# A change to a kernel

A Trainium2 kernel in raw Bass. Each change is traced through the code before it is run; then its result is given, and at the end why.

## The inputs

From the reference program:

~~~python
D_MODEL = 2048
BATCH = 1
SEQ = 256
DEPTH = 2
N_MIXERS = 2
N_RET_LAYERS = (DEPTH + 1) // 2
N_POOL_LAYERS = DEPTH // 2
EPS = 1e-6
N_RET_HEADS = 8
RET_QK_DIM = D_MODEL
RET_V_DIM = 2 * D_MODEL
RET_HEAD_QK = RET_QK_DIM // N_RET_HEADS
RET_HEAD_V = RET_V_DIM // N_RET_HEADS
RET_GATE_DIM = RET_V_DIM
RET_IN_COLS = 2 * RET_QK_DIM + RET_V_DIM + RET_GATE_DIM
RET_CHUNK = 128
ROPE_BASE = 10000.0
POOL_WIDTH = 2 * D_MODEL
POOL_WINDOWS = (2, 4, 8, 16)
POOL_GROUPS = len(POOL_WINDOWS)
POOL_GROUP_DIM = POOL_WIDTH // POOL_GROUPS
DEPTH_2 = 1
Q_BLOCK = 128
ROPE_THETA = 10000.0
NORM_EPS = 1e-6
MLA_HEADS = 8
MLA_NOPE_DIM = 128
MLA_ROPE_DIM = 64
MLA_V_DIM = 128
MLA_Q_LORA = 512
MLA_KV_LORA = 256
MLA_OUT = MLA_HEADS * MLA_V_DIM
DIFF_HEADS = 4
DIFF_HEAD_DIM = 128
DIFF_V_DIM = 2 * DIFF_HEAD_DIM
DIFF_W = DIFF_HEADS * 2 * DIFF_HEAD_DIM
DIFF_OUT = DIFF_HEADS * DIFF_V_DIM
MIX_WIDTH = MLA_OUT + DIFF_OUT
IN_WIDTH = sum(IN_SPLITS)
MEM_TOKENS = 256
X_HEADS = 4
def setup_inputs(seed=0):
    out = dict(first_inputs(seed))
    for name, value in second_inputs(seed + 1).items():
        if name != "x":
            out[name + "_2"] = value
    return out
def setup_inputs(seed=0):
    import zlib
    import numpy as np
    out = dict(_drawn_inputs(seed))
    spreads = {}
    factors = {'pool_b_grp': 5.028,
     'g_mix_2': 3.021,
     'g_q_lat_2': 8.0,
     'g_kv_lat_2': 8.0,
     'lambda_k1_2': 8.0,
     'g_diff_sub_2': 4.928,
     'g_xattn_2': 8.0,
     'g_mem_2': 8.0,
     'g_ffn_2': 4.295,
     'g_final_2': 2.738}
    for name, (base, spread) in spreads.items():
        noise = np.random.default_rng([zlib.crc32(name.encode()), seed]).standard_normal(out[name].shape)
        drawn = base * np.exp(spread * noise) if base else spread * noise
        out[name] = __import__('jax').numpy.asarray(drawn.astype(out[name].dtype))
    for name, factor in factors.items():
        out[name] = (out[name] * factor).astype(out[name].dtype)
    return out
~~~

## The kernel

This version passes the check below. Parts that the changes do not touch are left out, as marked.

~~~python
import math
from contextlib import ExitStack
import concourse.bass as bass
from concourse import mybir
import numpy as np
F32 = mybir.dt.float32
F32R = mybir.dt.float32r
I32 = mybir.dt.int32
ACT = mybir.ActivationFunctionType
ALU = mybir.AluOpType
AXX = mybir.AxisListType.X
P = 128
SEQ = 256
TT = SEQ // P
D = 2048
KT = D // P
NB = 512
UK = 4
RAW = 4
HS = 4
LS = 4
# ... lines 22 to 24 left out
RET_HEADS, RET_DK, RET_DV = 8, 256, 512
RET_PAIRS = RET_HEADS // 2
# ... lines 27 to 37 left out
G_RET, G_GN, G_POOL, G_PS, G_FN = 0, 16, 48, 64, 96
# ... lines 39 to 45 left out
class Pos:
    def __init__(self, at, i=None, step=0):
        self.at, self.i, self.step = at, i, step
    def __add__(self, n):
        return Pos(self.at + n, self.i, self.step)
    def __sub__(self, n):
        return Pos(self.at - n, self.i, self.step)
    def __mod__(self, m):
        assert self.step % m == 0
        return self.at % m
    def __floordiv__(self, m):
        assert self.step % m == 0
        return Pos(self.at // m, self.i, self.step // m)
    def value(self, times=1, plus=0):
        v = self.at * times + plus
        return v if self.i is None else self.i * (self.step * times) + v
class Steps:
    def __init__(self, eng, sem):
        self.eng, self.sem, self.pos = eng, sem, Pos(0)
# ... lines 65 to 70 left out
        self.top, self.step = self.pos.at, step
# ... lines 72 to 76 left out
def build(nc, x, ret_w_in, ret_w_out, pool_w_in, pool_w_grp, pool_b_grp, pool_w_out, final_norm, mem, positions,
# ... lines 78 to 80 left out
    with ExitStack() as ctx:
        def sb(name, shape, dt=F32):
            return ctx.enter_context(nc.sbuf_tensor(name, shape, dt))
        def sem(name):
            return ctx.enter_context(nc.semaphore(name))
# ... lines 86 to 89 left out
        raw = sb("raw", [P, RAW, 2, 2, NB])
        hi = sb("hi", [P, HS, 2, NB], F32R)
        lo = sb("lo", [P, LS, 2, NB], F32R)
        X = sb("X", [P, TT, D])
        xh, xl = stage(("xh", [P, KT, SEQ], F32R), ("xl", [P, KT, SEQ], F32R))
# ... lines 95 to 98 left out
        xT, = stage(("xT", [P, KT, SEQ]))
        ah = sb("ah", [P, 8, SEQ], F32R)
# ... lines 101 to 107 left out
        gain1 = sb("gain1", [P, P])
# ... lines 109 to 122 left out
        RS = stat[:, 12:14]
# ... lines 124 to 148 left out
        rqn, rkn, rtmp, rqT, rkT, rv, rz, rg, dec, rcs, qblk = stage(
# ... lines 150 to 154 left out
        def landed(tile):
# ... lines 156 to 160 left out
        rgT = [landing(tile[:, :, :]) for tile in (rqn, rkn)]
# ... lines 162 to 195 left out
        across = [nc.dram_tensor(f"across{n}", (TT * P, 4, 4 * BK), F32).ap() for n in range(2)]
        def bank(name):
            return ctx.enter_context(nc.psum_tensor(name, [P, NB], F32))
        pair = [[bank(f"job{p}{t}") for t in range(TT)] for p in range(2)]
        gbank = [bank(f"group{n}") for n in range(2)]
        abank = [bank(f"att{n}") for n in range(2)]
        raw_landed = [sem(f"raw_landed{n}") for n in range(RAW)]
        hi_ready, lo_ready, half_used = sem("hi_ready"), sem("lo_ready"), sem("half_used")
        drained = [sem("drained0"), sem("drained1")]
        group_filled, group_hi, group_done = sem("group_filled"), sem("group_hi"), sem("group_done")
        att_filled, att_read = sem("att_filled"), sem("att_read")
        ident_in = sem("ident_in")
        u_landed, m_mixed, m_high, m_low = sem("u_landed"), sem("m_mixed"), sem("m_high"), sem("m_low")
        t_blocked, t_out, t_in, t_high, t_low = sem("t_blocked"), sem("t_out"), sem("t_in"), sem("t_high"), sem("t_low")
        xt_high, xt_low, rk_ready, dq_ready = sem("xt_high"), sem("xt_low"), sem("rk_ready"), sem("dq_ready")
        mem_in, x_in = ([sem(f"{n}_in{c}") for c in range(4)] for n in ("mem", "x"))
# ... lines 212 to 218 stand in the diff
        dec_in, bb_in, cnt_in, fn_in, gf_in = sem("dec_in"), sem("bb_in"), sem("cnt_in"), sem("fn_in"), sem("gf_in")
        rsk_ready, dve_step = sem("rsk_ready"), sem("dve_step")
        squares, inverse, rms_ready, rs_both = sem("squares"), sem("inverse"), sem("rms_ready"), sem("rs_both")
        gn_inverse, gn_ready, gates = sem("gn_inverse"), sem("gn_ready"), sem("gates")
        lam_sums, lam_exp = sem("lam_sums"), sem("lam_exp")
        rope_arg, rope_ready, roped, w_roped, m_roped = (
            sem("rope_arg"), sem("rope_ready"), sem("roped"), sem("w_roped"), sem("m_roped"))
        maxes, probs, o_scaled = sem("maxes"), sem("probs"), sem("o_scaled")
        x_renewed, out_ready, stored = sem("x_renewed"), [sem("out_ready0"), sem("out_ready1")], sem("stored")
        ctx.enter_context(nc.allow_non_contiguous_dma(reason="positions are small"))
        block = ctx.enter_context(nc.Block())
        RU, RJ, RG, RA = 0, 0, 0, 0
# ... lines 231 to 259 left out
        XLG, XLQ = XQ_G + 2, OUT3_Q
        OUT4_U, OUT4_J, OUT4_G, OUT4_Q = XU + 12, XJ + 3, XLG + 6, XLQ + 2
        FU, FJ, FG, FQ = OUT4_U + 4, OUT4_J + 4, OUT4_G + 2, OUT4_Q + 2
        TR, TP = 0, 2 * RET_PAIRS
# ... lines 264 to 268 left out
        DOWN_U, DOWN_J = FU - 4 + 12 * FC, FJ - 4 + 6 * FC
# ... lines 270 to 280 left out
        def ret_turned(i, n):
            return 4 * i + n
# ... lines 283 to 292 left out
        def wait_job(eng, U_end):
            eng.wait_ge(half_used, U_end.value(2))
        def half_bank(c):
            return pair[(DOWN_J + c) % 2][c // 2]
        def wait_drained(eng, J):
            eng.wait_ge(drained[J % 2], (J // 2).value(plus=1))
        @block.sync
        def _(sp):
            def load(U, src, k=UK, n=NB):
                if not (U.i is None and U.at < RAW):
                    sp.wait_ge(lo_ready, U.value(2, -2 * RAW + 2))
                dst = raw[:, U % RAW].rearrange("p a b n -> p (a b) n")
                if n > NB:
                    dst = raw[:, U % RAW].rearrange("p a b n -> p a (b n)")
                sp.dma_start(dst[:, 0:k, 0:n], src).then_inc(raw_landed[U % RAW], 16)
            def rows(w, k0, col, n=NB, k=UK):
                return w[bass.ds(k0, k * P), bass.ds(col, n)].rearrange("(k p) n -> p k n", p=P)
            w_ret, w_ro, w_pi, w_po = ret_w_in[0], ret_w_out[0], pool_w_in[0], pool_w_out[0]
# ... lines 311 to 319 stand in the diff
                if u == 0:
                    for c in range(4):
                        sp.dma_start(*columns(X, x, c)).then_inc(x_in[c], 16)
                elif u == 1:
                    for n, table in enumerate((ret_cos, ret_sin)):
                        sp.dma_start(rcs[:, n], table.rearrange("(t p) c -> p t c", p=P)).then_inc(rcs_in, 16)
                    sp.dma_start(ident[:, :], identity).then_inc(ident_in, 16)
                    decay_of(0)
                elif u == 2:
                    sp.dma_start(gain2[:, 0:G_DF + 2], gains_b).then_inc(gains2_in, 16)
                else:
                    for n, v in enumerate((lambda_q1, lambda_k1, lambda_q2, lambda_k2)):
# ... lines 332 to 354 stand in the diff
                U = U + 8
                for c in range(2):
                    for j in range(2):
                        for u in range(4):
                            load(U + (8 * c + 4 * j + u), rows(w_ret, 512 * u, h * 1024 + (2 * D + 2 * D * c + NB * j)))
                U = U + 16
                if not first:
                    for j in range(4):
                        for u in range(2):
                            load(U + (2 * j + u), rows(w_ro, h * 1024 + (512 * u - 1024), NB * j))
# ... lines 365 to 369 left out
            def pool_turn(i):
                U, J, _, _ = pool_at(i)
                first, g = i == 0, i
                for c in range(2):
# ... lines 374 to 376 left out
                    if c == 0:
                        wait_drained(sp, J - (5 if i > 1 else 1))
                        if first:
                            sp.dma_start(cnt[:, :, :], counts.broadcast_to([P, POOL_GROUPS, PAD])).then_inc(cnt_in, 16)
                        sp.dma_start(bb[:, :], pool_b_grp[0, bass.ds(g, 1), :].broadcast_to([P, POOL_GW])).then_inc(bb_in, 16)
# ... lines 382 to 392 left out
            sp.dma_start(fnb, final_norm.rearrange("(a n) -> a n", a=1).broadcast_to([P, D])).then_inc(fn_in, 16)
# ... lines 394 to 407 left out
            sp.wait_ge(group_filled, DO_G[3] + 1)
            sp.wait_ge(t_out, 16 * (NQ + 1))
            sp.dma_start(memT[:, :, :], mem_turned).then_inc(memT_in, 16)
            for c in range(4):
                sp.dma_start(*columns(memn, mem, c)).then_inc(mem_in[c], 16)
# ... lines 413 to 419 left out
            def ffn_turn(i, n):
                U = ffn_at(None if n == 0 else i)[0]
                c = 0 if n == 0 else i
                if n == 0:
                    for u in range(4):
                        load(U + 2 * u, rows(w_gate[0], 512 * u, 0))
                        load(U + (2 * u + 1), rows(w_up[0], 512 * u, 0))
                        if u == 1:
                            sp.wait_ge(half_used, 2 * FU)
                            sp.dma_start(gfb[:, :], g_final.rearrange("(a n) -> a n", a=1).broadcast_to([P, D])).then_inc(gf_in, 16)
# ... lines 430 to 447 left out
            for t in range(TT):
                for n in range(4):
                    c = (0, 1, 2, 3)[n] if t == 0 else (0, 1, 3, 2)[n]
                    cols = slice(NB * c, NB * (c + 1))
                    if t == 1 and c in (1, 2):
                        sp.wait_ge(out_ready[1], c)
                    else:
                        sp.wait_ge(out_ready[0], (c + 1) if t == 0 else (5 if c == 0 else 6))
                    sp.dma_start(out_v[:, t, cols], X[:, t, cols]).then_inc(stored, 16)
            sp.wait_ge(stored, 16 * 4 * TT)
# ... lines 458 to 491 left out
        @block.scalar
        def _(act):
            counted = Steps(act, squares)
            def sum_of_squares(src, n, to):
                if counted.pos.at:
# ... lines 497 to 509 stand in the diff
                    act.activation(hi[:, (U.at * 2 + h) % HS, :, 0:n], src, ACT.Copy).then_inc(hi_ready, 1)
            def group_split(G, dst, k, gain=None, col=0):
                act.wait_ge(group_filled, G.value(plus=1))
                b = gbank[G % 2]
                if gain is None:
                    act.activation(dst[:, k:k + 2, :], b[:, :].rearrange("p (k s) -> p k s", k=2),
                                   ACT.Copy).then_inc(group_hi, 1)
                else:
                    act.activation(dst[:, k, :], b[:, 0:SEQ], ACT.Copy, scale=gain[:, col:col + 1])
                    act.activation(dst[:, k + 1, :], b[:, SEQ:2 * SEQ], ACT.Copy,
                                   scale=gain[:, col + 1:col + 2]).then_inc(group_hi, 1)
            def turned_high(n, turned, dst, k0):
                act.wait_ge(t_in, 64 * (n + 1))
                for k in range(4):
                    ins = act.activation(tokens_of(dst, k0 + k), rows_of(turned)[:, k], ACT.Copy,
                                         scale=gain_cur[:, k0 + k:k0 + k + 1])
                ins.then_inc(t_high, 1)
# ... lines 527 to 534 left out
            def copy_across(n, dst, turned, ready):
                act.wait_ge(t_in, 64 * (n + 1))
                act.activation(dst.rearrange("p k (b c) -> p k b c", c=BK), rows_of(turned), ACT.Copy).then_inc(ready, 1)
            def drain(J, U_end, dst, scale, func=ACT.Copy, n=NB):
                wait_job(act, U_end)
                for t in range(TT):
                    ins = act.activation(dst(t), pair[J % 2][t][:, 0:n], func, scale=scale[:, t:t + 1])
                ins.then_inc(drained[J % 2], 1)
# ... lines 543 to 545 left out
            def root(dst, src, n):
                act.wait_ge(inverse, n)
                act.activation(dst, src, ACT.Sqrt).then_inc(rms_ready, 1)
# ... lines 549 to 553 left out
            def turn_tail(U, G, gain, col, units, ahead, m=None):
                for n in range(4 * units + 4):
                    if n >= ahead:
                        split_hi(U + n)
                    for c in range(4):
                        if n - 1 == turned_behind(c, units, m is not None):
                            if m is not None and c < 3:
                                x_across(m, c, gain, col)
                            else:
                                turn_two(G - (0 if m is None else 6), c, gain, col)
            def given_high(src, dst, k0, gain, col, done, part=range(4)):
                for k in part:
                    ins = act.activation(dst[:, k0 % dst.shape[1] + k, :], src[:, k0 + k, :], ACT.Copy,
                                         scale=gain[:, col + k0 + k:col + k0 + k + 1])
                    if k % 2:
                        ins.then_inc(done, 1)
# ... lines 570 to 583 stand in the diff
                    square(X, c)
                root(RS, MS, 1)
                act.wait_ge(rms_ready, 1)
                act.activation(RSK, RS, ACT.Copy, scale=RET_DK ** -0.5).then_inc(rsk_ready, 1)
                act.wait_ge(rsk_ready, 1)
            def ret_turn(i):
                U, J, _ = ret_at(i)
                first, last = i == 0, i == RET_PAIRS - 1
                def gate_job(U_end, J):
                    drain(J, U_end, lambda t: rz[:, 1, t, :], RS, ACT.Silu)
                if not first:
                    split_hi(U)
                    split_hi(U + 1)
                    if i == 1:
                        gate_job(U, J - 1)
                    split_hi(U + 2)
# ... lines 600 to 618 stand in the diff
                        drain(J, U, lambda t: rkn[:, t, :], RSK)
                U, J = U + 4, J + 1
                for u in range(4):
# ... lines 622 to 628 stand in the diff
                    act.wait_ge(rope_arg, 1)
                    act.activation(cos2[:, :, :], arg[:, 0], ACT.Sin)
                    act.activation(sin2[:, :, :], arg[:, 1], ACT.Sin).then_inc(rope_ready, 1)
                for u in range(4):
                    split_hi(U + u)
                    if u == 1:
                        drain(J, U, lambda t: rv[:, 1, t, :], RS)
# ... lines 636 to 639 left out
                for u in range(4):
                    split_hi(U + u)
                    if u == 1:
                        drain(J, U, lambda t: rz[:, 0, t, :], RS, ACT.Silu)
# ... lines 644 to 661 left out
            def pad_group(i, c):
# ... lines 663 to 666 left out
                act.activation(upad[:, :, PAD:].rearrange("p k (b c) -> p k b c", c=BK), rows_of(unT[c]),
                               ACT.Copy).then_inc(u_landed, 1)
            def mixed_high(i, c):
                act.wait_ge(m_mixed, 2 * i + c + 1)
                act.activation(mh[:, 4 * c:4 * c + 4, :], mixed_of(i)[:, :, PAD:], ACT.Copy).then_inc(m_high, 1)
            def pool_turn(i):
# ... lines 673 to 679 left out
                for u in range(4):
                    split_hi(U + u)
                    if u == 1:
                        drain(J, U, lambda t: un[:, 0, t, :], RS)
# ... lines 684 to 686 left out
                for u in range(4):
                    split_hi(U + u)
                    if u == 1:
                        drain(J, U, lambda t: un[:, 1, t, :], RS)
                        pad_group(i, 0)
                U, J = U + 4, J + 1
                for u in range(4):
                    split_hi(U + u)
                    if u == 1:
                        drain(J, U, lambda t: pz[:, 0, t, :], RS, ACT.Silu)
# ... lines 697 to 699 left out
                for j in range(2):
# ... lines 701 to 704 left out
                    if j == 0:
                        drain(J, U, lambda t: pz[:, 1, t, :], RS, ACT.Silu)
# ... lines 707 to 928 left out
        def _(dve):
            steps = Steps(dve, dve_step)
            def then(ins):
                steps.mark(ins)
                steps.wait()
            def split_lo(U, n=NB, halves=(0, 1), across=False, back=LS):
                for h in halves:
                    dve.wait_ge(hi_ready, U.value(2, h + 1))
                    if not (U.i is None and U.at * 2 + h < LS):
                        dve.wait_ge(half_used, U.value(2, h - back + 1))
                    src = raw[:, U % RAW, :, h, :] if across else raw[:, U % RAW, h, :, 0:n]
                    dve.tensor_tensor(lo[:, (U.at * 2 + h) % LS, :, 0:n], src,
                                      hi[:, (U.at * 2 + h) % HS, :, 0:n].bitcast(F32), ALU.subtract).then_inc(lo_ready, 1)
            def group_low(G, Q, dst, high, k, gain=None, col=0):
                dve.wait_ge(group_hi, Q.value(plus=1))
                b = gbank[G % 2]
                if gain is None:
                    dve.tensor_tensor(dst[:, k:k + 2, :], b[:, :].rearrange("p (k s) -> p k s", k=2),
                                      high[:, k:k + 2, :].bitcast(F32), ALU.subtract).then_inc(group_done, 1)
# ... lines 948 to 956 left out
            def turned_low(n, turned, dst, high, k0):
# ... lines 958 to 962 left out
                ins.then_inc(t_low, 1)
# ... lines 964 to 972 left out
            def blocks(n, blk, src):
                if n:
                    dve.wait_ge(t_out, 16 * n)
                for t in range(TT):
                    ins = dve.transpose(blk[:, t].rearrange("p q (k c) -> p k q c", c=BK),
                                        src[:, t].rearrange("p (k q c) -> p k q c", q=4, c=BK))
                ins.then_inc(t_blocked, 1)
# ... lines 980 to 994 left out
            def turn_tail(U, J, G, Q, gain, col, units, ahead, crossed=0, m=None):
                for n in range(4 * units + 4):
# ... lines 997 to 1005 left out
                    for c in range(4):
                        if n - 1 == turned_behind(c, units, m is not None):
                            if m is not None and c < 3:
                                x_crossed(m, c, gain, col)
                            else:
                                skipped = 0 if m is None else 6
                                turn_two(G - skipped, Q - skipped, c, gain, col)
            def given_low(src, dst, high, k0, gain, col, ready, done, part=range(4)):
                for k in part:
                    if k % 2 == 0:
                        dve.wait_ge(ready, (k0 + k) // 2 + 1)
                    at = k0 % dst.shape[1] + k
                    ins = dve.scalar_tensor_tensor(dst[:, at, :], src[:, k0 + k, :],
                                                   gain[:, col + k0 + k:col + k0 + k + 1],
                                                   high[:, at, :].bitcast(F32), ALU.mult, ALU.subtract)
                    if k % 2:
# ... lines 1022 to 1033 stand in the diff
                dve.tensor_scalar(gain_df[:, :], gain2[:, G_DF:G_DF + 2], 1.0 - LAMBDA_INIT, None, ALU.mult)
                dve.wait_ge(tab_in, 16 * 6)
                then(dve.tensor_copy(POSF, posi[:, :]))
                for t in range(TT):
                    ins = dve.tensor_scalar(ang[:, t, :], invb[:, :], POSF[:, t:t + 1], None, ALU.mult)
                then(ins)
            def sine_argument(n, part, shift):
                then(dve.tensor_scalar(turns[:, n], ang[:, :, :], 1.0 / TWO_PI, part, ALU.mult, ALU.add))
                then(dve.tensor_scalar(turns[:, n], turns[:, n], ROUND, None, ALU.add))
                then(dve.tensor_scalar(turns[:, n], turns[:, n], -ROUND, None, ALU.add))
                then(dve.scalar_tensor_tensor(arg[:, n], turns[:, n], -PI_A, ang[:, :, :], ALU.mult, ALU.add))
                then(dve.scalar_tensor_tensor(arg[:, n], turns[:, n], -PI_B, arg[:, n], ALU.mult, ALU.add))
                then(dve.scalar_tensor_tensor(arg[:, n], turns[:, n], -PI_C, arg[:, n], ALU.mult, ALU.add))
                then(dve.tensor_scalar(arg[:, n], arg[:, n], shift, PI_SAFE, ALU.add, ALU.min))
                return dve.tensor_scalar(arg[:, n], arg[:, n], -PI_SAFE, None, ALU.max)
# ... lines 1049 to 1057 left out
            def rope_tile(qn_, t):
                if t:
                    steps.wait()
                v = qn_[:, t, :].rearrange("p (h a c) -> p h a c", h=2, a=2)
                m = rtmp[:, :, :].rearrange("p n (h a c) -> p n h a c", h=2, a=2)
                for n in range(2):
                    cs = rcs[:, n, t, :].unsqueeze(1).broadcast_to([P, 4, P])
                    ins = dve.tensor_tensor(rtmp[:, n, :].rearrange("p (a c) -> p a c", c=P),
                                            qn_[:, t, :].rearrange("p (a c) -> p a c", c=P), cs, ALU.mult)
                then(ins)
                dve.tensor_tensor(v[:, :, 0], m[:, 0, :, 0], m[:, 1, :, 1], ALU.subtract)
                ins = dve.tensor_tensor(v[:, :, 1], m[:, 0, :, 1], m[:, 1, :, 0], ALU.add)
                if t:
# ... lines 1071 to 1076 stand in the diff
                                                   rz[:, hd, t, :], ALU.mult, ALU.mult)
                ins.then_inc(gates, 1)
            def turn_gated(i, hd):
                dve.wait_ge(gates, 2 * i + hd + 1)
                blocks(ret_turned(i, 2 + hd), rblk, rg[:, hd])
            def head_out(hd, A):
# ... lines 1083 to 1093 left out
                for t in range(TT):
                    dve.tensor_scalar(rg[:, hd, t, :], b[t][:, :], MV[:, hd, t, 0:1], None, ALU.subtract).then_inc(att_read, 1)
            def ret_turn(i):
                U, J, A = ret_at(i)
                first, last = i == 0, i == RET_PAIRS - 1
                if not first:
# ... lines 1100 to 1108 left out
                    else:
                        accumulate(J - 1, U, 3)
                    split_lo(U + 2)
                    if i == 1:
                        turn_gated(0, 1)
# ... lines 1114 to 1152 stand in the diff
                    lambda_sums()
                U, J = U + 4, J + 1
                split_lo(U)
                dve.wait_ge(dec_in, 16 * (i + 1))
                for hd in range(2):
                    dve.wait_ge(att_filled, (A + hd).value(plus=1))
                    b = abank[(A + hd) % 2]
                    dve.tensor_tensor(sT[:, hd, 0:SEQ], b[:, 0:SEQ], dec[:, hd, :], ALU.mult)
                    dve.tensor_tensor(sT[:, hd, SEQ:3 * P], b[:, SEQ:3 * P], dec[:, hd, 0:P], ALU.mult).then_inc(att_read, 1)
# ... lines 1162 to 1208 left out
            def window(i, c, s):
# ... lines 1210 to 1213 left out
                src, to, shift = (upad if s == 0 else (wsum, wmix)[(s - 1) % 2]), (wsum, wmix)[s % 2], 1 << s
                then(dve.tensor_tensor(to[:, :, PAD:], src[:, :, PAD:], src[:, :, PAD - shift:PAD + SEQ - shift], ALU.add))
            def mix(i, c):
# ... lines 1217 to 1221 left out
                dve.tensor_tensor(to[:, :, near], to[:, :, near], upad[:, :, near], ALU.subtract).then_inc(m_mixed, 1)
            def mixed_low(i, c):
                dve.wait_ge(m_high, 2 * i + c + 1)
                dve.tensor_tensor(ml[:, 4 * c:4 * c + 4, :], mixed_of(i)[:, :, PAD:],
                                  mh[:, 4 * c:4 * c + 4, :].bitcast(F32), ALU.subtract).then_inc(m_low, 1)
# ... lines 1227 to 1333 left out
            def rope_block(j, t):
# ... lines 1335 to 1338 left out
                src = wn[:, j % 2].rearrange("p t (n c) -> p t n c", n=4)
# ... lines 1340 to 1632 left out
            dve.tensor_tensor(xs, xs, gfb[:, 2 * NB:3 * NB], ALU.mult).then_inc(x_renewed, 1)
# ... lines 1634 to 1637 left out
            dve.tensor_scalar(xs, xs, RS[:, 1:2], None, ALU.mult).then_inc(out_ready[0], 1)
            norm_half(1, 3)
        @block.tensor
        def _(pe):
            def unit(U, J, oh, ol, k0, start=False, stop=False, n=NB, groups=None, filled=group_done, halves=(0, 1)):
                if start and not (J.i is None and J.at < 2):
                    pe.wait_ge(drained[J % 2], (J // 2).value())
                for h in halves:
                    if groups is not None:
                        pe.wait_ge(filled, (groups[h] if isinstance(groups, tuple) else groups + h).value(plus=1))
                    H = U.at * 2 + h
                    first, last = start and h == halves[0], stop and h == halves[-1]
                    pe.wait_ge(hi_ready, U.value(2, h + 1))
                    for k in range(2):
                        for t in range(TT):
                            kt, ts = k0 + 2 * h + k, slice(P * t, P * (t + 1))
                            o, w = pair[J % 2][t][:, 0:n], hi[:, H % HS, k, 0:n]
                            pe.matmul(o, oh[:, kt, ts], w, start=first and k == 0, stop=False)
                            pe.matmul(o, ol[:, kt, ts], w, start=False, stop=False)
                    pe.wait_ge(lo_ready, U.value(2, h + 1))
                    for k in range(2):
                        for t in range(TT):
                            kt, ts = k0 + 2 * h + k, slice(P * t, P * (t + 1))
                            ins = pe.matmul(pair[J % 2][t][:, 0:n], oh[:, kt, ts], lo[:, H % LS, k, 0:n],
                                            start=False, stop=last and k == 1)
                    ins.then_inc(half_used, 1)
# ... lines 1664 to 1692 left out
                                    start=kk == 0, stop=kk == 1)
                ins.then_inc(att_filled, 1)
            def values(A, hd):
                att_free(A)
                pe.matmul(abank[A % 2][:, :], sT[:, hd, 0:P], rv[:, hd, 0, :], start=True, stop=True).then_inc(att_filled, 1)
                A = A + 1
# ... lines 1699 to 1714 stand in the diff
                    U, J = U + 4, J + 1
                pe.wait_ge(t_in, 64 * (ret_turned(i, 0) + 1))
                pe.wait_ge(rk_ready, i + 1)
                scores(A, 0)
                scores(A + 1, 1)
                JV = J
                for j in range(2):
                    for u in range(4):
                        unit(U + u, J, xh, xl, 4 * u, start=u == 0, stop=u == 3)
# ... lines 1724 to 1729 left out
                if not first:
                    for j in range(4):
                        for u in range(2):
                            if j == 0:
                                pe.wait_ge(t_low, TR + 2 * i - 1 + u)
# ... lines 1735 to 1737 left out
            def out_and_turn(U, J, G, units, oh=ah, ol=al, k0=0, awaited=lambda j, u: None, behind=lambda n: None,
                             order=None, turned=None, crossing=False):
                order = order or [(j, u) for j in range(4) for u in range(units)]
                for n, (j, u) in enumerate(order):
                    if turned is not None and j == 0:
                        pe.wait_ge(t_low, turned - 1 + u)
                    unit(U + n, J + j, oh, ol, k0 + 4 * u, start=u == 0, stop=u == units - 1, groups=awaited(j, u))
# ... lines 1745 to 1754 left out
            def first_job_crossed(U, J, G, JD, m):
                for u in range(4):
                    unit(U + u, J, xh, xl, 4 * u, start=u == 0, stop=u == 3, groups=G if u == 3 else Pos(6 * m + 2 * u),
                         filled=group_done if u == 3 else xt_low)
# ... lines 1759 to 1763 left out
            def pool_turn(i):
# ... lines 1765 to 1785 left out
                if not first:
                    for j in range(4):
                        for u in range(2):
                            if j == 0:
                                pe.wait_ge(t_low, TP + 2 * i - 1 + u)
# ... lines 1791 to 1951 left out
            for u in range(4):
                unit(Pos(XQU + u), Pos(XJ + 1), xh, xl, 4 * u, start=u == 0, stop=u == 3,
                     groups=Pos(12 + 2 * u), filled=xt_low)
# ... lines 1955 to 1980 left out
            for j in range(4):
                unit(Pos(OUT4_U + j), Pos(OUT4_J + j), ah, al, 0, start=True, stop=True,
                     groups=Pos(XLG + 4) if j == 0 else None)
# ... lines 1984 to 2008 left out
            def half_unit(t, c):
                U, ts, o = DOWN_U + c, slice(P * t, P * (t + 1)), half_bank(c)[:, :]
# ... lines 2011 to 2047 left out
def shape_constants():
    import numpy as np
    f = np.float32
    half = RET_DK // 2
# ... lines 2052 to 2082 left out
~~~

## The check

Each version is built for the chip and then run in the instruction-level simulator with its race detector on. The run must end, and the outputs must be finite and agree with the reference within bounds. A version can fail by a data race, a semaphore race, a deadlock, NaN or inf, wrong values, a read of memory that it has not written, or a refusal by the build. The simulator fills memory that was never written with NaN and refuses most reads of bytes that still belong to an earlier tile.

## Change 1, to the kernel above

~~~diff
--- before.py
+++ after.py
@@ -212,7 +212,9 @@
         xT_in, memT_in = [sem(f"xT_in{c}") for c in range(5)], sem("memT_in")
         cleared = sem("cleared")
         x_high, x_low, mem_high, mem_low = sem("x_high"), sem("x_low"), sem("mem_high"), sem("mem_low")
-        raw_first = sem("raw_first")
+        raw_first, raw_begun = [sem(f"raw_first{k}") for k in range(2)], sem("raw_begun")
+        xT_first = sem("xT_first")
+        first_high, first_low = sem("first_high"), sem("first_low")
         half_done, half_summed = sem("half_done"), sem("half_summed")
         d_inverse, d_root, q_ready = sem("d_inverse"), sem("d_root"), sem("q_ready")
         gains2_in, gains1_in, tab_in, rcs_in = sem("gains2_in"), sem("gains1_in"), sem("tab_in"), sem("rcs_in")
@@ -311,9 +313,9 @@
             w_grp = pool_w_grp[0].rearrange("g k n -> (g k) n")
             def columns(dst, src, c):
                 return dst[:, :, NB * c:NB * (c + 1)], src[0].rearrange("(t p) d -> p t d", p=P)[:, :, NB * c:NB * (c + 1)]
-            def turned_x(k, n, c):
+            def turned_x(k, n, landed):
                 sp.dma_start(xT[:, k:k + n, :], x_turned[:, k:k + n, :]
-                             ).then_inc(xT_in[c], 16)
+                             ).then_inc(landed, 16)
             def decay_of(h):
                 sp.dma_start(dec[:, :, :], decay[bass.ds(h * 2, 2)].rearrange("h p c -> p h c")).then_inc(dec_in, 16)
             def small_tables(u):
@@ -332,23 +334,35 @@
                         sp.dma_start(lamb[:, n, :], v.broadcast_to([P, P])).then_inc(tab_in, 16)
                     sp.dma_start(invb[:, :], inv_freq.broadcast_to([P, 96])).then_inc(tab_in, 16)
                     sp.dma_start(posi[:, :], positions[0].rearrange("(t p) -> p t", p=P)).then_inc(tab_in, 16)
+            def first_loads():
+                begin = raw[:, 0].rearrange("p a b n -> p (a b) n")
+                for k in range(2):
+                    turned_x(k, 1, xT_first if k == 0 else xT_in[4])
+                    sp.dma_start(begin[:, k:k + 1, :], rows(w_ret, P * k, 0, k=1)).then_inc(raw_first[k], 16)
+                turned_x(2, 2, xT_in[0])
+                sp.dma_start(begin[:, 2:4, :], rows(w_ret, 256, 0, k=2)).then_inc(raw_landed[0], 16)
+                second = raw[:, 1].rearrange("p a b n -> p (a b) n")
+                sp.dma_start(second[:, 0:2, :], rows(w_ret, 0, D, k=2)).then_inc(raw_begun, 16)
+                sp.dma_start(second[:, 2:4, :], rows(w_ret, 256, D, k=2)).then_inc(raw_landed[1], 16)
+                for n in range(2, 8):
+                    if n % 2 == 0:
+                        turned_x(2 * n, 4, xT_in[n // 2])
+                    load(Pos(RU + n), rows(w_ret, 512 * (n // 2), D * (n % 2)))
+                    if n == 5:
+                        small_tables(0)
+                    elif n == 6:
+                        small_tables(1)
+                    elif n == 7:
+                        small_tables(2)
+                        small_tables(3)
             def ret_turn(i):
                 U, _, A = ret_at(i)
                 first, h = i == 0, i
-                for c in range(2):
+                if first:
+                    first_loads()
+                for c in range(0 if first else 2):
                     for u in range(4):
-                        if first and c == 0 and u == 0:
-                            half = raw[:, 0].rearrange("p a b n -> p (a b) n")
-                            turned_x(0, 2, 4)
-                            sp.dma_start(half[:, 0:2, :], rows(w_ret, 0, h * NB, k=2)).then_inc(raw_first, 16)
-                            turned_x(2, 2, 0)
-                            sp.dma_start(half[:, 2:4, :], rows(w_ret, 256, h * NB, k=2)).then_inc(raw_landed[0], 16)
-                        else:
-                            if first and c == 0:
-                                turned_x(4 * u, 4, u)
-                            load(U + (4 * c + u), rows(w_ret, 512 * u, h * NB + D * c))
-                        if first and c == 1:
-                            small_tables(u)
+                        load(U + (4 * c + u), rows(w_ret, 512 * u, h * NB + D * c))
                     if c == 0 and not first:
                         sp.wait_ge(att_read, (A - 4).value())
                         decay_of(h)
@@ -497,13 +511,14 @@
                     counted.wait()
                 counted.mark(act.activation(junk[:, 0:n], src, ACT.Square, accum_out=to))
             def split_hi(U, n=NB, halves=(0, 1), across=False, back=HS):
-                if U.i is None and U.at == 0:
-                    act.wait_ge(raw_first, 16)
+                if U.i is None and U.at < 2:
+                    if U.at:
+                        act.wait_ge(raw_begun, 16)
                 else:
                     act.wait_ge(raw_landed[U % RAW], (U // RAW).value(16, 16))
                 for h in halves:
-                    if U.i is None and U.at == 0 and h == 1:
-                        act.wait_ge(raw_landed[0], 16)
+                    if U.i is None and U.at < 2 and h == 1:
+                        act.wait_ge(raw_landed[U.at], 16)
                     if not (U.i is None and U.at * 2 + h < HS):
                         act.wait_ge(half_used, U.value(2, h - back + 1))
                     src = raw[:, U % RAW, :, h, :] if across else raw[:, U % RAW, h, :, 0:n]
@@ -570,14 +585,21 @@
             act.dma_start(gain1[:, 0:G_FN + KT], gains_a).then_inc(gains1_in, 16)
             act.wait_ge(gains1_in, 16)
             act.activation(cos2[:, 0, 0:KT], gain1[:, 0:KT], ACT.Copy)
-            for h in range(2):
-                act.wait_ge(xT_in[4 - 4 * h], 16)
-                given_high(xT, xh, 0, gain1, G_RET, x_high, range(2 * h, 2 * h + 2))
-                split_hi(Pos(0), halves=(h,))
-            for c in range(1, 4):
-                act.wait_ge(xT_in[c], 16)
-                given_high(xT, xh, 4 * c, gain1, G_RET, x_high)
-                split_hi(Pos(c))
+            for k in range(2):
+                act.wait_ge(xT_in[4] if k else xT_first, 16)
+                given_high(xT, xh, 0, gain1, G_RET, x_high, range(k, k + 1))
+                act.wait_ge(raw_first[k], 16)
+                ins = act.activation(hi[:, 0, k], raw[:, 0, 0, k], ACT.Copy)
+                ins.then_inc(first_high if k == 0 else hi_ready, 1)
+            act.wait_ge(xT_in[0], 16)
+            given_high(xT, xh, 0, gain1, G_RET, x_high, range(2, 4))
+            split_hi(Pos(0), halves=(1,))
+            split_hi(Pos(1))
+            for n in range(2, 8):
+                if n % 2 == 0:
+                    act.wait_ge(xT_in[n // 2], 16)
+                    given_high(xT, xh, 2 * n, gain1, G_RET, x_high)
+                split_hi(Pos(n))
             def first_scales():
                 for c in range(4):
                     act.wait_ge(x_in[c], 16)
@@ -600,19 +622,19 @@
                     split_hi(U + 3)
                     turned_high(ret_turned(i - 1, 2), rgT[0], ah, 0)
                 U = U + 4
+                for u in range(0 if first else 4):
+                    split_hi(U + u)
+                    if u == 1:
+                        act.wait_ge(t_low, TR + 2 * i - 1)
+                        drain(J, U, lambda t: rqn[:, t, :], RS)
+                        turned_high(ret_turned(i - 1, 3), rgT[1], ah, 4)
+                U, J = U + 4, J + 1
+                if first:
+                    first_scales()
                 for u in range(4):
                     split_hi(U + u)
                     if first and u == 0:
-                        first_scales()
-                    if u == 1:
-                        if not first:
-                            act.wait_ge(t_low, TR + 2 * i - 1)
-                        drain(J, U, lambda t: rqn[:, t, :], RS)
-                        if not first:
-                            turned_high(ret_turned(i - 1, 3), rgT[1], ah, 4)
-                U, J = U + 4, J + 1
-                for u in range(4):
-                    split_hi(U + u)
+                        drain(J - 1, U - 1, lambda t: rqn[:, t, :], RS)
                     if u == 1:
                         if not first:
                             act.wait_ge(t_low, TR + 2 * i)
@@ -622,7 +644,7 @@
                     split_hi(U + u)
                     if u == 1:
                         drain(J, U, lambda t: rv[:, 0, t, :], RS)
-                    if u == 2:
+                    if u == (3 if first else 2):
                         copy_across(ret_turned(i, 1), rkT[:, :, :], rkL, rk_ready)
                 U, J = U + 4, J + 1
                 if first:
@@ -1022,12 +1044,24 @@
                         ins.then_inc(done, 1)
             dve.memset(junk[:, :], 0.0).then_inc(cleared, 1)
             dve.wait_ge(gains1_in, 16)
-            for h in range(2):
-                given_low(xT, xl, xh, 0, gain1, G_RET, x_high, x_low, range(2 * h, 2 * h + 2))
-                split_lo(Pos(0), halves=(h,))
-            for c in range(1, 4):
-                given_low(xT, xl, xh, 4 * c, gain1, G_RET, x_high, x_low)
-                split_lo(Pos(c))
+            def first_part(k):
+                src, top = xT[:, k, :], xh[:, k, :].bitcast(F32)
+                return dve.scalar_tensor_tensor(xl[:, k, :], src, gain1[:, G_RET + k:G_RET + k + 1], top,
+                                                ALU.mult, ALU.subtract)
+            for k in range(2):
+                dve.wait_ge(first_high if k == 0 else hi_ready, 1)
+                ins = first_part(k)
+                if k:
+                    ins.then_inc(x_low, 1)
+                dve.tensor_tensor(lo[:, 0, k], raw[:, 0, 0, k], hi[:, 0, k].bitcast(F32), ALU.subtract
+                                  ).then_inc(first_low if k == 0 else lo_ready, 1)
+            given_low(xT, xl, xh, 0, gain1, G_RET, x_high, x_low, range(2, 4))
+            split_lo(Pos(0), halves=(1,))
+            split_lo(Pos(1))
+            for n in range(2, 8):
+                if n % 2 == 0:
+                    given_low(xT, xl, xh, 2 * n, gain1, G_RET, x_high, x_low)
+                split_lo(Pos(n))
             def angles():
                 dve.wait_ge(gains2_in, 16)
                 dve.tensor_tensor(gain_in[:, :], gain1[:, G_FN:G_FN + KT], gain2[:, G_MIX:G_MIX + KT], ALU.mult)
@@ -1071,6 +1105,19 @@
                     ins.then_inc(roped, 1)
                 else:
                     steps.mark(ins)
+            def rotate_first(U, J):
+                split_lo(U)
+                wait_drained(dve, J)
+                rope_tile(rqn, 0)
+                split_lo(U + 1)
+                rope_tile(rqn, 1)
+                dve.wait_ge(roped, 1)
+                blocks(ret_turned(0, 0), qblk, rqn)
+                split_lo(U + 2)
+                wait_drained(dve, J + 1)
+                rope_tile(rkn, 0)
+                split_lo(U + 3)
+                rope_tile(rkn, 1)
             def gate(hd):
                 for t in range(TT):
                     ins = dve.scalar_tensor_tensor(rg[:, hd, t, :], rg[:, hd, t, :], GS[:, 2 * hd + t:2 * hd + t + 1],
@@ -1114,39 +1161,46 @@
                     split_lo(U + 3)
                     turned_low(TR + 2 * i - 2, rgT[0], al, ah, 0)
                 U = U + 4
-                split_lo(U)
                 if first:
                     invert(1)
                     dve.wait_ge(rcs_in, 32)
-                split_lo(U + 1)
-                if not first:
+                    rotate_first(U + 4, J)
+                else:
+                    split_lo(U)
+                    split_lo(U + 1)
                     turned_low(TR + 2 * i - 1, rgT[1], al, ah, 4)
                     dve.wait_ge(t_out, 16 * ret_turned(i, 0))
-                wait_drained(dve, J)
-                rope_tile(rqn, 0)
-                split_lo(U + 2)
-                rope_tile(rqn, 1)
-                split_lo(U + 3)
-                dve.wait_ge(roped, 2 * i + 1)
-                blocks(ret_turned(i, 0), qblk, rqn)
-                if first:
-                    angles()
-                    then(sine_argument(0, 0.25, math.pi / 2))
+                    wait_drained(dve, J)
+                    rope_tile(rqn, 0)
+                    split_lo(U + 2)
+                    rope_tile(rqn, 1)
+                    split_lo(U + 3)
+                    dve.wait_ge(roped, 2 * i + 1)
+                    blocks(ret_turned(i, 0), qblk, rqn)
                 U, J = U + 4, J + 1
-                split_lo(U)
-                split_lo(U + 1)
-                wait_drained(dve, J)
-                rope_tile(rkn, 0)
-                split_lo(U + 2)
-                rope_tile(rkn, 1)
-                split_lo(U + 3)
-                dve.wait_ge(roped, 2 * i + 2)
-                blocks(ret_turned(i, 1), qblk, rkn)
-                if first:
-                    sine_argument(1, 0.0, 0.0).then_inc(rope_arg, 1)
+                if not first:
+                    split_lo(U)
+                    split_lo(U + 1)
+                    wait_drained(dve, J)
+                    rope_tile(rkn, 0)
+                    split_lo(U + 2)
+                    rope_tile(rkn, 1)
+                    split_lo(U + 3)
+                    dve.wait_ge(roped, 2 * i + 2)
+                    blocks(ret_turned(i, 1), qblk, rkn)
                 U, J = U + 4, J + 1
                 for u in range(3):
                     split_lo(U + u)
+                    if first and u == 0:
+                        dve.wait_ge(roped, 2)
+                        blocks(ret_turned(0, 1), qblk, rkn)
+                        angles()
+                    if first and u > 0:
+                        ins = sine_argument(u - 1, (0.25, 0.0)[u - 1], (math.pi / 2, 0.0)[u - 1])
+                        if u == 1:
+                            then(ins)
+                        else:
+                            ins.then_inc(rope_arg, 1)
                 then(dve.tensor_copy(gain_cur[:, :], gain1[:, bass.ds(i * 8 + G_GN, 8)]))
                 split_lo(U + 3)
                 if first:
@@ -1699,16 +1753,29 @@
                 att_free(A)
                 pe.matmul(abank[A % 2][:, :], sT[:, hd, P:SEQ], rv[:, hd, 0, :], start=True, stop=False)
                 pe.matmul(abank[A % 2][:, :], sT[:, hd, SEQ:3 * P], rv[:, hd, 1, :], start=False, stop=True).then_inc(att_filled, 1)
+            def first_half_unit():
+                for k in range(2):
+                    pe.wait_ge(first_low if k == 0 else lo_ready, 1)
+                    for t in range(TT):
+                        o, ts = pair[0][t][:, :], slice(P * t, P * (t + 1))
+                        pe.matmul(o, xh[:, k, ts], hi[:, 0, k], start=k == 0, stop=False)
+                        pe.matmul(o, xl[:, k, ts], hi[:, 0, k], start=False, stop=False)
+                        ins = pe.matmul(o, xh[:, k, ts], lo[:, 0, k], start=False, stop=False)
+                ins.then_inc(half_used, 1)
             def ret_turn(i):
                 U, J, A = ret_at(i)
                 first = i == 0
-                for u in range(4):
-                    unit(U + u, J, xh, xl, 4 * u, start=u == 0, stop=u == 3, groups=Pos(2 * u) if first else None,
-                         filled=x_low)
-                U, J = U + 4, J + 1
-                for u in range(4):
-                    unit(U + u, J, xh, xl, 4 * u, start=u == 0, stop=u == 3)
-                U, J = U + 4, J + 1
+                for j in range(0 if first else 2):
+                    for u in range(4):
+                        unit(U + (4 * j + u), J + j, xh, xl, 4 * u, start=u == 0, stop=u == 3)
+                if first:
+                    first_half_unit()
+                    unit(U, J, xh, xl, 0, halves=(1,), groups=Pos(0), filled=x_low)
+                    unit(U + 1, J + 1, xh, xl, 0, start=True)
+                    for u in range(1, 4):
+                        unit(U + 2 * u, J, xh, xl, 4 * u, stop=u == 3, groups=Pos(2 * u), filled=x_low)
+                        unit(U + (2 * u + 1), J + 1, xh, xl, 4 * u, stop=u == 3)
+                U, J = U + 8, J + 2
                 for j in range(2):
                     for u in range(4):
                         unit(U + u, J, xh, xl, 4 * u, start=u == 0, stop=u == 3)
~~~

### Trace

1. Hunks in order.
 - Semaphores: `raw_first` becomes two; `raw_begun`, `xT_first`, `first_high`, `first_low` are added.
 - SP: `turned_x` takes the semaphore to raise; `first_loads` loads units 0 to 7 alternating q and k columns; tables move to after units 5, 6 and 7.
 - ACT `split_hi`: units 0 and 1 wait per half.
 - ACT opening: tile 0 and tile 1 split singly, then units 0 to 7 before the turn.
 - ACT `ret_turn`: in the first turn the q drain moves after unit 8's split; `copy_across` moves to u == 3.
 - DVE opening: `first_part` on `xl`, `lo`; units 0 to 7.
 - DVE `rotate_first`, and `ret_turn` with `angles` and `sine_argument` moved among units 12 to 14.
 - PE: `first_half_unit`, then jobs J and J+1 interleaved.

2. Does each loaded unit match the job that consumes it? SP issues `load(Pos(RU + n), rows(w_ret, 512 * (n // 2), D * (n % 2)))`, RU = 0. n = 2 brings rows 512, column 0; n = 3 rows 512, column D; n = 7 rows 1536, column D. PE runs `unit(U + 2 * u, J, xh, xl, 4 * u` and `U + (2 * u + 1), J + 1`: unit 2 is q with tiles 4 to 7, unit 7 is k with tiles 12 to 15. Unit 0 comes as `begin[:, k:k + 1, :]`, tiles 0 and 1 at `raw[:, 0, 0, k]`, then tiles 2 and 3. Unit 1 takes column D at rows 0 and 256. The old columns with h = 0 were the same 0 and D, so the weights agree.

3. Can a load semaphore be met early? Unit 0: `raw_first[0]`, `raw_first[1]` and `raw_landed[0]` each carry one DMA. Unit 1: `raw_begun` covers half 0, `raw_landed[1]` half 1, and `split_hi` waits `raw_landed[U.at]` at h == 1. Unit 4 then waits `(4 // 4).value(16, 16)` = 32 on slot 0; one increment from unit 0 and one from unit 4 give 32. The xT pieces use `xT_first`, `xT_in[4]`, `[0]`, then `[1]`, `[2]`, `[3]` for tiles 4, 8, 12; ACT waits `xT_in[n // 2]` at n = 2, 4, 6. Each carries one DMA.

4. Are raw slots overwritten early? Unit 4's load waits lo_ready >= 8 - 8 + 2 = 2, both halves of unit 0. `lo_ready` is raised at k = 1 (1) and at half 1 (2). The k = 0 subtraction precedes the k = 1 one on DVE, whose queue the Trainium skill's PSUM page calls strict FIFO. Unit 7 waits 8, units 0 to 3. ACT's reads precede these through `hi_ready`.

5. Counts of x_high and x_low. `given_high` raises only for odd k: the part (0,) raises nothing, (1,) gives 1, tiles 2 and 3 give 2, then 3, 4 and so on to 8. `given_low` on tiles 2, 3 waits 2; at 2n = 4 it waits 3 and 4; at 12, 7 and 8. `x_low`: 1 from `first_part(1)`, 2 from tile 3. PE half 1 of unit 0 uses `groups=Pos(0)` with h = 1, so waits 2; unit 2 waits 3 and 4; unit 6 waits 7 and 8. The k units need no new wait, coming after them on PE.

6. Who fills the operands of `first_half_unit`? PE waits first_low >= 1 for k = 0. DVE raised it after `first_part(0)` wrote xl[0] and after lo[0, 0]; DVE had waited `first_high`, raised by ACT after xh[0] and hi[0, 0]. For k = 1 the chain is hi_ready 1, then lo_ready 1. The reads of `xT` by DVE rest on ACT's landing waits in that same chain. All four operands are ordered.

7. Accumulation flags. Each t has its own bank in `pair[0]`; `start=k == 0` falls on the first matmul of each. Half 1 has start False. Unit 1 starts `pair[1]`. q and k groups are open together but in different banks, so the PSUM page's warning on two groups in one bank does not arise. J = 0 and 1 need no drained wait.

8. `half_used` and slots: PE issues units 0 to 7 in number order, one count per half: 1 from `first_half_unit`, 2 from half 1, 16 after unit 7. ACT's split of unit 2 waits 1 and 2; unit 7 waits 11 and 12. DVE has the same numbers. Each refers to work already fed.

9. Drains. In the first ACT turn U goes 0, 4, 8 and J is 1. `drain(J - 1, U - 1, ...)` waits half_used 14; the last q unit, 6, gives exactly 14. k drains at 16. Could ACT read a bank PE writes? Unit 7 writes `pair[1]` while ACT reads `pair[0]`. PE unit 8 is J = 2 and waits drained[0] >= 1. RS is ready: `first_scales` precedes, its root waiting DVE's `invert(1)`, which now follows unit 7's low split.

10. Is there a cycle through units 8 to 15? ACT splits 8, drains q, splits 9 (half_used 16), drains k. DVE: low 8, drained[0], rope, low 9, rope, roped 1, `blocks(0)`, low 10, drained[1], rope, low 11. ACT's split of 11 needs 20, unit 9, whose low comes after only the q drain. DVE then does low 12, roped 2, `blocks(1)` after t_out 16, `angles`, low 13, low 14. ACT's split of 15 needs 28, unit 13, and only then `copy_across` waits t_in 128, from `blocks(1)`. PE waits rk_ready after unit 15. The engine issuing the turned DMAs is left out; the printed waits give no cycle. ACT waits `rope_arg` after unit 15's split; DVE raises it after low 14. The tables come from SP after unit 7's load, which needs only lo_ready 8.

11. Scratch on DVE. Could `rtmp` be rewritten while read? `rope_tile(rqn, 1)` ends raising `roped`; `dve.wait_ge(roped, 1)` stands before `rope_tile(rkn, 0)`, and tile 1 begins with `steps.wait()`. `qblk` is refilled only after t_out 16. `sine_argument(0)` follows `angles`, which ends in `then(ins)`; its last instruction is waited, and the second writes slice 1. ACT reads both slices after `rope_arg`.

12. Could moved work share bytes with a staged tile? The definition of `stage` is left out. The q drain into rqn waits 14, after xl 12 to 15 was formed from xT, so that order holds. The rcs load now follows unit 6's wait of 6, later than the old wait of 4. The tiles `turns` and `arg` cannot be placed from the printed lines; the later sine work overlaps rv's first drain, as the old `sine_argument(1, ...)` already could.

13. Later turns: `U + (4 * j + u), J + j` repeats the old order, then U + 8 and J + 2; ACT and DVE keep their waits t_low, t_out and roped 2i + 1, 2i + 2.

14. Nothing found fails. The riskiest new access is PE's read of xh, xl, hi and lo tile by tile in `first_half_unit`, closed by `pe.wait_ge(first_low if k == 0 else lo_ready, 1)`. The forecast is a pass, with the unseen placement of the sine tiles as the remaining doubt.

Verdict before the run: it passes the check (chance of passing: 85 in 100).

### Result

The version passed the check.

## Why change 1 passed

A near version deadlocked:

~~~text
DeadlockException: Deadlock detected!
simulate(): machine quiescent with 8 timeline(s) still parked — deadlock:
  The program has branches, so an instruction said to be still to come may never run.
  Core 0: PE is stuck at I-7960 (EventSemaphore, just before kernel.py:1706): x_low (Sem144) is 7 and must be >= 8. Everything found on this core that adds to it has run; DVE I-4026 (TensorScalarPtr, kernel.py:1040) is the last in program order.
  Core 0: PL is stuck at I-876 (DMACopy, kernel.py:478): t_blocked (Sem119) is 0 and must be >= 1. DVE I-4072 (StreamTranspose, kernel.py:999) would add 1, but comes 15 instructions after I-4050, where DVE is stuck; 52 more instructions would add to it.
[cut]
~~~

From that version to this one:

~~~diff
--- before.py
+++ after.py
@@ -1047,8 +1047,11 @@
             def first_part(k):
                 src, top = xT[:, k, :], xh[:, k, :].bitcast(F32)
-                dve.scalar_tensor_tensor(xl[:, k, :], src, gain1[:, G_RET + k:G_RET + k + 1], top, ALU.mult, ALU.subtract)
+                return dve.scalar_tensor_tensor(xl[:, k, :], src, gain1[:, G_RET + k:G_RET + k + 1], top,
+                                                ALU.mult, ALU.subtract)
             for k in range(2):
                 dve.wait_ge(first_high if k == 0 else hi_ready, 1)
-                first_part(k)
+                ins = first_part(k)
+                if k:
+                    ins.then_inc(x_low, 1)
                 dve.tensor_tensor(lo[:, 0, k], raw[:, 0, 0, k], hi[:, 0, k].bitcast(F32), ALU.subtract
                                   ).then_inc(first_low if k == 0 else lo_ready, 1)
~~~

The pass rests on counters staying whole when unit 0 is split tile by tile. `x_low` is most exposed: `given_low` raises it only on odd `k`, so its calls give 1 (tiles 2 and 3) plus 2 each for tiles 4 to 7, 8 to 11 and 12 to 15, which is 7. PE's last use is `unit(U + 2 * u, J, ..., groups=Pos(2 * u), filled=x_low)` with u = 3, whose second half waits 6 + 1 + 1 = 8. The eighth count comes from `if k: ins.then_inc(x_low, 1)` after `first_part(1)`.

The near version issued the same arithmetic but dropped that increment. Its message is exactly this sum: "x_low (Sem144) is 7 and must be >= 8", with everything that adds to it already run. PE stops there. Pool's wait on `t_blocked` is behind DVE, which is stuck at I-4050; by the code DVE likely waits in `split_lo` of unit 8 for `hi_ready` 18, before it reaches any wait on a drain, because ACT's `split_hi` of that half needs `half_used` 14 and PE has stopped at 13, though the message as printed does not name that wait.

With the increment, `x_low` is 1 after tile 1 and 2 after tile 3, so every wait (2, then 3 to 8) also matches the tiles it names. In the near version the earlier waits would each have been met by a later pair of tiles, so only the last could never be met. The deciding rule, that a wait must be reachable by the increments issued, comes from the code and the message.

On a chip. No chip run of this version is shown, and a pass in the simulator leaves that open.

The trace in hindsight. The forecast was right. Step 5 decided it: it counted `x_low` as 1 from `first_part(1)`, 2 from tile 3, and unit 6 waiting 7 and 8, which is the sum the near version missed by one. The recounts of `half_used` (14 for the q drain, 16 for k, 20 and 28 for the splits of units 11 and 15), of `lo_ready` (2 and 8) and of `raw_landed[0]` (32) agree with the code. Step 12 rested on the left-out `stage` definition; the pass settles in the simulator its doubt about where the sine tiles lie. Step 10 left out the engine issuing the turned DMAs; the pass shows no cycle there.

To carry over. When one call that raises a semaphore is split into single-tile pieces, recount every increment against the last wait on it, since a helper that signals only on odd tiles must be matched by hand-written code that replaces one of its pairs.
